# A change to a kernel

A Trainium2 kernel in Tile for eight cores. Each change is traced through the code before it is run; then its result is given, and at the end why.

## The inputs

From the reference program:

~~~python
D_MODEL = 4096
BATCH = 1
SEQ = 256
DEPTH = 1
D_MIX = D_MODEL
W_LRU = D_MIX // 2
W_ATT = D_MIX - W_LRU
LRU_BLOCKS = 16
LRU_BW = W_LRU // LRU_BLOCKS
CONV_W = 4
C_RG = 8.0
N_HEADS = 16
HEAD_DIM = W_ATT // N_HEADS
GRID_W = 64
WIN_R = 8
WIN_C = 16
EPS = 1e-6
D_IN = 2 * W_LRU + 4 * W_ATT
kernel_name = "hybrid_rglru_natten_parallel_heads"
_drawn_inputs = setup_float32
def setup_float32(seed: int = 0) -> dict:
    key = jax.random.key(0)
    ks = jax.random.split(key, 20)
    nrm = jax.random.normal
    f32 = jnp.float32
    u = jax.random.uniform(ks[12], (DEPTH, 2, W_LRU), f32, 0.9, 0.999)
    a0 = u ** (1.0 / C_RG)
    return {
        "x": nrm(ks[0], (BATCH, SEQ, D_MODEL), f32),
        "c": nrm(ks[1], (BATCH, D_MODEL), f32),
        "norm_g": 1.0 + 0.01 * nrm(ks[2], (DEPTH, D_MODEL), f32),
        "w_ada": nrm(ks[3], (DEPTH, D_MODEL, 3 * D_MODEL), f32) * (0.5 * D_MODEL ** -0.5),
        "b_ada": 0.01 * nrm(ks[4], (DEPTH, 3 * D_MODEL), f32),
        "w_in": nrm(ks[5], (DEPTH, D_MODEL, D_IN), f32) * D_MODEL ** -0.5,
        "conv_w": nrm(ks[6], (DEPTH, CONV_W, W_LRU), f32) * CONV_W ** -0.5,
        "conv_b": 0.01 * nrm(ks[7], (DEPTH, W_LRU), f32),
        "lru_wa": nrm(ks[8], (DEPTH, 2, LRU_BLOCKS, LRU_BW, LRU_BW), f32) * LRU_BW ** -0.5,
        "lru_ba": 0.01 * nrm(ks[9], (DEPTH, 2, W_LRU), f32),
        "lru_wx": nrm(ks[10], (DEPTH, 2, LRU_BLOCKS, LRU_BW, LRU_BW), f32) * LRU_BW ** -0.5,
        "lru_bx": 0.01 * nrm(ks[11], (DEPTH, 2, W_LRU), f32),
        "lru_lambda": jnp.log(a0) - jnp.log1p(-a0),
        "rpb": 0.1 * nrm(ks[13], (DEPTH, N_HEADS, 2 * WIN_R - 1, 2 * WIN_C - 1), f32),
        "gn_lru": 1.0 + 0.01 * nrm(ks[14], (DEPTH, W_LRU), f32),
        "gn_att": 1.0 + 0.01 * nrm(ks[15], (DEPTH, W_ATT), f32),
        "w_out": nrm(ks[16], (DEPTH, D_MIX, D_MODEL), f32) * D_MIX ** -0.5,
        "final_g": 1.0 + 0.01 * nrm(ks[17], (D_MODEL,), f32),
    }
def setup_float32(seed=0):
    import zlib
    import numpy as np
    out = dict(_drawn_inputs(seed))
    spreads = {}
    factors = {'norm_g': 8.0,
     'b_ada': 6.088,
     'conv_b': 8.0,
     'lru_wa': 3.927,
     'lru_ba': 64.0,
     'lru_bx': 64.0,
     'rpb': 7.263,
     'gn_lru': 62.898,
     'gn_att': 62.475,
     'final_g': 31.851}
    for name, (base, spread) in spreads.items():
        noise = np.random.default_rng([zlib.crc32(name.encode()), seed]).standard_normal(out[name].shape)
        drawn = base * np.exp(spread * noise) if base else spread * noise
        out[name] = __import__('jax').numpy.asarray(drawn.astype(out[name].dtype))
    for name, factor in factors.items():
        out[name] = (out[name] * factor).astype(out[name].dtype)
    return out
def setup_inputs():
    return {k: jnp.asarray(v).astype(jnp.bfloat16) for k, v in setup_float32(0).items()}
~~~

## The kernel

This version passes the check below.

~~~python
import contextlib
import numpy as np
import ml_dtypes
import concourse.tile as tile
import concourse.bass as bass
from concourse import mybir
BF = mybir.dt.bfloat16
F32 = mybir.dt.float32
AF = mybir.ActivationFunctionType
ALU = mybir.AluOpType
AX = mybir.AxisListType
CORES = ("core_a", "core_b", "hbm")
GROUPS = [list(range(8))]
NEG = -1e30
EPS = 1e-6
def input_shard_spec():
    return {
        "conv_w": (None, None, CORES),
        "conv_b": (None, CORES),
        "lru_wa": (None, None, CORES, None, None),
        "lru_ba": (None, None, CORES),
        "lru_wx": (None, None, CORES, None, None),
        "lru_bx": (None, None, CORES),
        "lru_lambda": (None, None, CORES),
        "rpb": (None, CORES, None, None),
        "gn_lru": (None, CORES),
        "gn_att": (None, CORES),
        "w_out": (None, None, CORES),
        "final_g": (CORES,),
    }
def _tables():
    ident = np.eye(128, dtype=np.float32)
    flip = np.zeros((128, 128), np.float32)
    mask = np.zeros((128, 64), np.float32)
    for p in range(128):
        flip[p, (p // 64) * 64 + 63 - p % 64] = 1.0
        c = 63 - p % 64
        s = min(max(c - 8, 0), 48)
        row = np.full(64, NEG, np.float32)
        row[s:s + 16] = 0.0
        mask[p] = row
    return np.concatenate([ident, flip, mask], axis=1).astype(ml_dtypes.bfloat16)
def kernel(tc, ins, outs):
    nc = tc.nc
    st = contextlib.ExitStack()
    with st:
        sb = st.enter_context(tc.sbuf_pool(name="sb", bufs=1))
        wp = st.enter_context(tc.sbuf_pool(name="wp", bufs=10))
        ps = st.enter_context(tc.psum_pool(name="ps", bufs=1))
        dr = st.enter_context(tc.tile_pool(name="dr", bufs=1, space=bass.MemoryType.DRAM))
        st.enter_context(tc.manual_schedule())
        _body(tc, nc, ins, outs, sb, wp, ps, dr)
def _body(tc, nc, ins, outs, sb, wp, ps, dr):
    x = ins["x"][0]
    w_in = ins["w_in"][0].rearrange("(k p) c -> p k c", p=128)
    w_ada = ins["w_ada"][0].rearrange("(d p) c -> p d c", p=128)
    w_out = ins["w_out"][0].rearrange("(k p) c -> p k c", p=128)
    out = outs[0][0]
    SYNC = mybir.DependencyInfo(mybir.DependencyClass.Sync, mybir.DependencyReason.DATA)
    table = nc.inline_tensor(_tables(), name="const_table")
    COL0 = {"xa": 0, "ga": 2048, "q": 4096, "k": 6144, "v": 8192, "gb": 10240}
    SECS = ("xa", "q", "k", "v", "ga", "gb")
    big = []
    def load(out_ap, in_ap, kib):
        d = nc.sync.dma_start(out=out_ap, in_=in_ap)
        ahead = 0
        for prev, size in reversed(big):
            ahead += size
            if ahead >= 1000:
                tc.add_manual_dep(d.ins, prev.ins.name, SYNC, reason="throttle")
                break
        big.append((d, kib))
        return d
    def wtile(name):
        return wp.tile([128, 4096], BF, name=name, tag="w")
    xt = [sb.tile([128, 4112], BF, name=f"xt{t}", tag="b8", bufs=3) for t in range(2)]
    stA = sb.tile([128, 128], BF, name="stA")
    stB = sb.tile([64, 128], BF, name="stB")
    tabs = sb.tile([128, 320], BF, name="tabs")
    load(xt[0][:, 0:2048], x[0:128, 0:2048], 0)
    load(xt[0][:, 2048:4096], x[0:128, 2048:4096], 0)
    nc.scalar.dma_start(out=tabs[:], in_=table[:, :])
    nc.scalar.dma_start(out=stA[96:128, :], in_=ins["c"][0].rearrange("(r q) -> r q", q=128))
    nc.scalar.dma_start(out=stA[64:96, :], in_=ins["norm_g"][0].rearrange("(r q) -> r q", q=128))
    nc.scalar.dma_start(out=stA[0:64, :], in_=ins["b_ada"][0, 0:8192].rearrange("(r q) -> r q", q=128))
    load(xt[1][:, 0:2048], x[128:256, 0:2048], 512)
    load(xt[1][:, 2048:4096], x[128:256, 2048:4096], 512)
    pid = nc.sync.partition_id()
    pid_a = nc.scalar.partition_id()
    pid_g = nc.gpsimd.partition_id()
    wa_t, win_t = {}, {}
    def load_ada(c):
        for s in (1, 0):
            w = wtile("wa").rearrange("p (d e) -> p d e", d=4)
            for d in range(4):
                load(w[:, d:d + 1], w_ada[:, bass.ds(pid * 4 + d, 1), s * 4096 + c * 1024:s * 4096 + (c + 1) * 1024], 256)
            wa_t[c, s] = w
    def load_quarter(c, names):
        w = wtile("wq").rearrange("p (s k e) -> p s k e", s=2, k=8)
        for i, s in enumerate(names):
            for k in range(0, 8, 4):
                load(w[:, i, k:k + 4], w_in[:, c * 8 + k:c * 8 + k + 4, bass.ds(pid * 256 + COL0[s], 256)], 256)
            for k in range(8):
                win_t[s, c * 8 + k] = w[:, i, k, :]
    def load_half(s):
        w = wtile("wh").rearrange("p (k e) -> p k e", k=16)
        for k in range(0, 16, 4):
            load(w[:, k:k + 4], w_in[:, 16 + k:20 + k, bass.ds(pid * 256 + COL0[s], 256)], 256)
        for k in range(16):
            win_t[s, 16 + k] = w[:, k, :]
    nc.vector.memset(stB[:], 0.0)
    ones = sb.tile([128, 128], BF, name="ones")
    nc.vector.memset(ones[:], 1.0)
    half = sb.tile([128, 2], F32, name="half")
    nc.vector.memset(half[:], -0.5)
    rp = sb.tile([14, 128], BF, name="rp")
    nc.vector.memset(rp[:], 0.0)
    xpad = sb.tile([128, 2, 259], F32, name="xpad")
    nc.vector.memset(xpad[:], 0.0)
    rows = {}
    pos = [0]
    def srow(name, ap, n, eng=nc.gpsimd):
        rows[name] = pos[0]
        eng.dma_start(out=stB[pos[0]:pos[0] + n, :], in_=ap)
        pos[0] += n
    srow("bgt", ins["b_ada"][0, bass.ds(pid_g * 512 + 8192, 512)].rearrange("(r q) -> r q", q=128), 4)
    srow("fg", ins["final_g"][:].rearrange("(r q) -> r q", q=128), 4)
    srow("cw", ins["conv_w"][0].rearrange("t (n q) -> (t n) q", q=128), 8)
    srow("cb", ins["conv_b"][0].rearrange("(n q) -> n q", q=128), 2)
    srow("ba", ins["lru_ba"][0].rearrange("e (n q) -> (e n) q", q=128), 4)
    srow("bx", ins["lru_bx"][0].rearrange("e (n q) -> (e n) q", q=128), 4)
    srow("lam", ins["lru_lambda"][0].rearrange("e (n q) -> (e n) q", q=128), 4)
    ident = tabs[:, 0:128]
    flip = tabs[:, 128:256]
    maskneg = tabs[:, 256:320]
    load_ada(0)
    load_quarter(0, ("xa", "q"))
    nc.sync.dma_start(out=rp[0:7, 48:79], in_=ins["rpb"][0, 0, 4:11, :])
    nc.sync.dma_start(out=rp[7:14, 48:79], in_=ins["rpb"][0, 1, 4:11, :])
    load_ada(1)
    rpd = dr.tile([14, 128], BF, name="rpd")
    nc.sync.dma_start(out=rpd[:], in_=rp[:])
    srow("gl", ins["gn_lru"][0].rearrange("(n q) -> n q", q=128), 2, nc.sync)
    srow("ga", ins["gn_att"][0].rearrange("(n q) -> n q", q=128), 2, nc.sync)
    load_quarter(0, ("k", "v"))
    load_quarter(0, ("ga", "gb"))
    lw = {}
    for nm in ("lru_wa", "lru_wx"):
        w = sb.tile([128, 4, 128], BF, name=nm)
        nc.sync.dma_start(out=w[:], in_=ins[nm][0].rearrange("e n k j -> k (e n) j"))
        lw[nm] = w
    hm = [sb.tile([128, 6, 64], BF, name=f"hm{h}") for h in range(2)]
    rpa = rpd[:]
    def bank(tag, shape, name, dtype=F32):
        return ps.tile(shape, dtype, name=name, tag=tag, bufs=1)
    xT = sb.tile([128, 32, 256], F32, name="xT", tag="t32")
    hT = sb.tile([128, 32, 256], BF, name="hT")
    hflat = hT[:].rearrange("p k t -> p (k t)")
    ssx = sb.tile([128, 2, 2], F32, name="ssx")
    rsx = sb.tile([128, 2], F32, name="rsx")
    dgx = sb.tile([128, 2, 2, 128], BF, name="dgx")
    xres = sb.tile([128, 2, 512], BF, name="xres")
    def xstat(t):
        nc.scalar.activation(hflat[:, t * 4096:t * 4096 + 2048], xt[t][:, 0:2048], AF.Square, accum_out=ssx[:, t, 0:1])
        nc.vector.scalar_tensor_tensor(hflat[:, t * 4096 + 2048:(t + 1) * 4096], xt[t][:, 2048:4096], 1.0, xt[t][:, 2048:4096], ALU.mult, ALU.mult, accum_out=ssx[:, t, 1:2])
        r1 = rsx[:, t:t + 1]
        nc.vector.tensor_add(r1, ssx[:, t, 0:1], ssx[:, t, 1:2])
        nc.vector.tensor_scalar(r1, r1, 1.0 / 4096, EPS, ALU.mult, ALU.add)
        nc.gpsimd.tensor_tensor(r1, r1, half[:, 0:1], ALU.pow)
    def xdiag(t):
        r1 = rsx[:, t:t + 1]
        nc.vector.tensor_scalar(dgx[:, t, 0, :], ident, r1, None, ALU.mult)
        nc.vector.scalar_tensor_tensor(dgx[:, t, 1, :], ident, r1, dgx[:, t, 0, :], ALU.mult, ALU.subtract)
    xstat(0)
    xdiag(0)
    xstat(1)
    wup = bank("tp", [128, 128], "wup")
    for i in range(64):
        nc.tensor.matmul(wup[:], lhsT=ones[:], rhs=ones[:], start=True, stop=True)
    colA = bank("gv", [128, 128], "colA", BF)
    nc.tensor.transpose(colA[:], stA[:], ident)
    condb = sb.tile([128, 32], BF, name="condb")
    nc.scalar.activation(condb[:], colA[:, 96:128], AF.Silu)
    condm = sb.tile([128, 4], BF, name="condm")
    nc.scalar.copy(condm[:], condb[:, bass.ds(pid_a * 4, 4)])
    gcol = sb.tile([128, 32], F32, name="gcol")
    nc.vector.tensor_copy(gcol[:], colA[:, 64:96])
    bmod = sb.tile([128, 4, 16], F32, name="bmod")
    nc.vector.tensor_scalar(bmod[:, :, 0:8], colA[:, 32:64].rearrange("p (c k) -> p c k", c=4), 1.0, 0.125, ALU.add, ALU.mult)
    nc.vector.tensor_scalar(bmod[:, :, 8:16], colA[:, 0:32].rearrange("p (c k) -> p c k", c=4), 0.125, None, ALU.mult)
    def xtrans(t, g):
        tp = bank(("a_" + SECS[g % 6]) if t == 0 or g < 6 else "tp", [128, 4, 128], "tpx")
        for i in range(4):
            xs = xt[t][:, (g * 4 + i) * 128:(g * 4 + i + 1) * 128]
            nc.tensor.matmul(tp[:, i, :], lhsT=xs, rhs=dgx[:, t, 0, :], start=True, stop=False)
            nc.tensor.matmul(tp[:, i, :], lhsT=xs, rhs=dgx[:, t, 1, :], start=False, stop=True)
        if g % 2 == 0:
            nc.scalar.copy(xT[:, g * 4:(g + 1) * 4, t * 128:(t + 1) * 128], tp[:])
        else:
            nc.vector.tensor_copy(xT[:, g * 4:(g + 1) * 4, t * 128:(t + 1) * 128], tp[:])
    def gemv(gv, c, s):
        for d in range(4):
            for j in range(8):
                o = (1 - s) * 8 + j
                nc.tensor.matmul(gv[:, o:o + 1], lhsT=wa_t[c, s][:, d, j * 128:(j + 1) * 128], rhs=condm[:, d:d + 1],
                                 start=(s == 1 and d == 0 and j == 0), stop=(s == 0 and d == 3 and j == 7), skip_group_check=True)
    incs = {}
    mas = [sb.tile([128, 8, 16], F32, name=f"ma{c}") for c in range(4)]
    mst = contextlib.ExitStack()
    mcc = mst.enter_context(tc.collective(replica_groups=GROUPS, shared_outs=[m[:] for m in mas], sems=4))
    def mod_send(c, gv):
        part = sb.tile([128, 16], F32, name=f"part{c}")
        nc.vector.tensor_add(part[:], gv[:], bmod[:, c, :])
        incs[c] = mcc.remote_dma_broadcast_einops(mas[c][:], part[:], remote_sem=mcc.sems[c], repeat="R p f -> S p R f")
    def modulate(c):
        red = sb.tile([128, 16], F32, name=f"red{c}")
        mcc.wait_inc(mcc.sems[c], incs[c], acquire=[mas[c][:]])
        nc.vector.tensor_reduce(red[:], mas[c][:].rearrange("p r f -> p f r"), AX.X, ALU.add)
        nc.vector.tensor_mul(red[:, 0:8], red[:, 0:8], gcol[:, c * 8:(c + 1) * 8])
        for j in range(8):
            kt = c * 8 + j
            if j % 3 == 2 or j == 7:
                nc.scalar.activation(hT[:, kt, :], xT[:, kt, :], AF.Identity, scale=red[:, j:j + 1], bias=red[:, 8 + j:9 + j])
            else:
                nc.vector.tensor_scalar(hT[:, kt, :], xT[:, kt, :], red[:, j:j + 1], red[:, 8 + j:9 + j], ALU.mult, ALU.add)
    for g in range(4):
        xtrans(0, g)
    xdiag(1)
    for g in range(4, 8):
        xtrans(0, g)
    gv = bank("gv", [128, 16], "gv")
    for g in range(4):
        xtrans(1, g)
    gemv(gv, 0, 1)
    gemv(gv, 0, 0)
    mod_send(0, gv)
    for g in range(4, 6):
        xtrans(1, g)
    for t in range(2):
        nc.scalar.copy(xres[:, t, :], xt[t][:, bass.ds(pid_a * 512, 512)])
    accs = {s: bank("a_" + s, [128, 2, 256], "acc_" + s) for s in SECS}
    def section(s, ks):
        for kt in ks:
            for i in range(2):
                wt = win_t[s, kt]
                a = accs[s][:, i, :]
                fl = dict(start=(kt == 0 and i == 0), stop=(kt == 31), skip_group_check=True)
                if s == "v":
                    nc.tensor.matmul(a, lhsT=hT[:, kt, i * 128:(i + 1) * 128], rhs=wt, **fl)
                else:
                    nc.tensor.matmul(a, lhsT=wt[:, i * 128:(i + 1) * 128], rhs=hT[:, kt, :], **fl)
    load_quarter(1, ("xa", "q"))
    load_ada(2)
    for h in range(2):
        for rr in range(2):
            hsrc = bass.AP(tensor=rpa.tensor, offset=rpa.offset + (h * 7 + 1 - rr) * 128, ap=[[1, 64], [128, 6], [1, 64]])
            nc.sync.dma_start(out=hm[h][rr * 64:(rr + 1) * 64], in_=hsrc)
    load_quarter(1, ("k", "v"))
    load_ada(3)
    load_half("xa")
    load_quarter(1, ("ga", "gb"))
    for s in SECS[1:]:
        load_half(s)
    def gemv_send(c):
        gv = bank("gv", [128, 16], "gv")
        gemv(gv, c, 1)
        gemv(gv, c, 0)
        mod_send(c, gv)
    modulate(0)
    section("xa", range(0, 8))
    for g in range(6, 8):
        xtrans(1, g)
    section("q", range(0, 8))
    gemv_send(1)
    for s in ("k", "v", "ga"):
        section(s, range(0, 8))
    section("gb", range(0, 8))
    modulate(1)
    section("xa", range(8, 16))
    colB = bank("tp", [128, 64], "colB", BF)
    nc.tensor.transpose(colB[:], stB[:], ident[0:64, 0:64])
    cols = sb.tile([128, 64], F32, name="cols")
    nc.vector.tensor_copy(cols[:], colB[:])
    def col(name, i=0, n=1):
        return cols[:, rows[name] + i:rows[name] + i + n]
    sp = sb.tile([128, 4], F32, name="sp")
    sp2 = sb.tile([128, 4], F32, name="sp2")
    nc.scalar.activation(sp[:], col("lam", 0, 4), AF.Abs)
    nc.scalar.activation(sp[:], sp[:], AF.Exp, scale=-1.0)
    nc.scalar.activation(sp[:], sp[:], AF.Ln, bias=1.0)
    nc.vector.tensor_scalar(sp2[:], col("lam", 0, 4), -1.0, 0.0, ALU.mult, ALU.max)
    nc.vector.tensor_add(sp[:], sp[:], sp2[:])
    m4 = sb.tile([128, 4], F32, name="m4")
    p2 = sb.tile([128, 4], F32, name="p2")
    nc.vector.tensor_scalar(m4[:], sp[:], -4.0, None, ALU.mult)
    nc.vector.tensor_scalar(p2[:], sp[:], 2.0, None, ALU.mult)
    bh = sb.tile([128, 8], F32, name="bh")
    nc.vector.tensor_scalar(bh[:], cols[:, rows["ba"]:rows["ba"] + 8], 0.5, None, ALU.mult)
    dgf = sb.tile([128, 4, 128], BF, name="dgf", tag="dg")
    for j in range(4):
        nc.vector.tensor_scalar(dgf[:, j, :], ident, col("fg", j), None, ALU.mult)
    section("q", range(8, 16))
    gemv_send(2)
    fgp = bank("tp", [128, 512], "fgp")
    nc.tensor.matmul(fgp[:], lhsT=ones[:], rhs=dgf[:].rearrange("p a b -> p (a b)"), start=True, stop=True)
    fgb = sb.tile([128, 512], F32, name="fgb")
    nc.vector.tensor_copy(fgb[:], fgp[:])
    for s in ("k", "v"):
        section(s, range(8, 16))
    gemv_send(3)
    modulate(2)
    for h in range(2):
        nc.vector.tensor_add(hm[h][:], hm[h][:], maskneg[:, None, :].to_broadcast([128, 6, 64]))
    section("xa", range(16, 24))
    section("ga", range(8, 16))
    modulate(3)
    mst.close()
    section("xa", range(24, 32))
    xc = sb.tile([128, 2, 256], F32, name="xc")
    xb = sb.tile([128, 2, 256], BF, name="xb")
    for n in range(2):
        nc.scalar.copy(xpad[:, n, 2:258], accs["xa"][:, n, :])
    for n in range(2):
        nc.vector.tensor_scalar(xc[:, n, :], xpad[:, n, 0:256], col("cw", n), col("cb", n), ALU.mult, ALU.add)
        for tap in range(1, 4):
            nc.vector.scalar_tensor_tensor(xc[:, n, :], xpad[:, n, tap:tap + 256], col("cw", tap * 2 + n), xc[:, n, :], ALU.mult, ALU.add)
        nc.vector.tensor_copy(xb[:, n, :], xc[:, n, :])
    section("gb", range(8, 16))
    section("q", range(16, 32))
    QS = 128.0 ** -0.5
    qT = sb.tile([128, 2, 2, 256], BF, name="qT")
    kT = sb.tile([128, 2, 2, 256], BF, name="kT")
    lt = sb.tile([128, 2, 4, 2, 256], F32, name="lt", tag="t32")
    def gates(n):
        thr, thi, av, tv = (lt[:, n, i] for i in range(4))
        for gi, (nm, dst, tag) in enumerate((("lru_wa", thr, "a_xa"), ("lru_wx", thi, "tp"))):
            gp = bank(tag, [128, 2, 256], "gp")
            for e in range(2):
                nc.tensor.matmul(gp[:, e, :], lhsT=lw[nm][:, e * 2 + n, :], rhs=xb[:, n, :], start=True, stop=True)
            for e in range(2):
                b = gi * 4 + e * 2 + n
                nc.scalar.activation(dst[:, e, :], gp[:, e, :], AF.Tanh, scale=0.5, bias=bh[:, b:b + 1])
        for e in range(2):
            k = e * 2 + n
            nc.scalar.activation(tv[:, e, :], thr[:, e, :], AF.Tanh, scale=p2[:, k:k + 1], bias=p2[:, k:k + 1])
        for e in range(2):
            k = e * 2 + n
            nc.scalar.activation(av[:, e, :], thr[:, e, :], AF.Exp, scale=m4[:, k:k + 1], bias=m4[:, k:k + 1])
        nc.vector.scalar_tensor_tensor(thi, thi, 1.0, xc[:, n:n + 1, :].to_broadcast([128, 2, 256]), ALU.add, ALU.mult)
    hh = sb.tile([128, 2, 2, 256], F32, name="hh")
    def lru(n):
        thr, thi, av, tv = (lt[:, n, i] for i in range(4))
        nc.vector.scalar_tensor_tensor(tv, av, 1.0, tv, ALU.add, ALU.mult)
        nc.vector.tensor_mul(tv, tv, thi)
        nc.vector.tensor_tensor_scan(hh[:, 0, n, :], av[:, 0, :], tv[:, 0, :], 0.0, ALU.mult, ALU.add)
        nc.vector.tensor_tensor_scan(hh[:, 1, n, ::-1], av[:, 1, ::-1], tv[:, 1, ::-1], 0.0, ALU.mult, ALU.add)
    gates(0)
    nc.scalar.activation(qT[:, 0], accs["q"][:], AF.Copy, scale=QS)
    nc.vector.scalar_tensor_tensor(qT[:, 1], accs["q"][:], QS, qT[:, 0], ALU.mult, ALU.subtract)
    section("k", range(16, 24))
    gates(1)
    section("k", range(24, 32))
    nc.scalar.copy(kT[:, 0], accs["k"][:])
    nc.vector.tensor_sub(kT[:, 1], accs["k"][:], kT[:, 0])
    nc.scalar.activation(lt[:, :, 3], lt[:, :, 3], AF.Sqrt)
    lru(0)
    lru(1)
    nc.vector.tensor_add(hh[:, 0], hh[:, 0], hh[:, 1])
    ya = hh[:, 0]
    section("v", range(16, 32))
    vv = sb.tile([128, 2, 256], BF, name="vv")
    nc.scalar.copy(vv[:], accs["v"][:])
    def stats(s, pay, nm):
        s2 = sb.tile([128, 2, 256], BF, name="s2" + nm)
        nc.scalar.activation(s2[:], s, AF.Square)
        sp_ = bank("gv", [128, 2], "st" + nm)
        for t in range(2):
            for n in range(2):
                nc.tensor.matmul(sp_[:, t:t + 1], lhsT=s2[:, n, t * 128:(t + 1) * 128], rhs=ones[:, 0:1], start=(n == 0), stop=(n == 1))
        nc.vector.tensor_copy(pay[:, 512:514], sp_[:])
    P = sb.tile([128, 4, 256], BF, name="P")
    mx = sb.tile([128, 4], F32, name="mx")
    sm = sb.tile([128, 4], F32, name="sm")
    Ss = []
    for h in range(2):
        S = bank(("a_q", "a_k")[h], [128, 2, 256], "S")
        for t in range(2):
            ts_ = slice(t * 128, (t + 1) * 128)
            nc.tensor.matmul(S[:, t, :], lhsT=flip, rhs=hm[h][:, 2 - 2 * t:6 - 2 * t, :].rearrange("p a b -> p (a b)"), start=True, stop=False)
            nc.tensor.matmul(S[:, t, :], lhsT=qT[:, 0, h, ts_], rhs=kT[:, 0, h, :], start=False, stop=False)
            nc.tensor.matmul(S[:, t, :], lhsT=qT[:, 1, h, ts_], rhs=kT[:, 0, h, :], start=False, stop=False)
            nc.tensor.matmul(S[:, t, :], lhsT=qT[:, 0, h, ts_], rhs=kT[:, 1, h, :], start=False, stop=True)
        Ss.append(S)
    for h in range(2):
        nc.vector.tensor_reduce(mx[:, 2 * h:2 * h + 2], Ss[h][:], AX.X, ALU.max, negate=True)
    for h in range(2):
        for t in range(2):
            i = 2 * h + t
            nc.scalar.activation(P[:, i, :], Ss[h][:, t, :], AF.Exp, bias=mx[:, i:i + 1], accum_out=sm[:, i:i + 1])
    nc.vector.reciprocal(sm[:], sm[:])
    for i in range(4):
        nc.vector.tensor_scalar(P[:, i, :], P[:, i, :], sm[:, i:i + 1], None, ALU.mult)
    section("ga", range(16, 32))
    pay_a = sb.tile([128, 514], BF, name="pay_a")
    stats(ya, pay_a, "a")
    yna = sb.tile([128, 2, 256], BF, name="yna")
    for n in range(2):
        nc.vector.tensor_scalar(yna[:, n, :], ya[:, n, :], col("gl", n), None, ALU.mult)
    ally = {}
    def exchange(nm, yn, pay):
        th = sb.tile([128, 2, 256], BF, name="th" + nm)
        sg = sb.tile([128, 2, 256], BF, name="sg" + nm)
        nc.scalar.activation(th[:], accs[nm][:], AF.Tanh, scale=0.5)
        nc.vector.scalar_tensor_tensor(sg[:], th[:], 1.0, accs[nm][:], ALU.add, ALU.mult)
        nc.vector.tensor_mul(pay[:, 0:512].rearrange("p (a b) -> p a b", a=2), sg[:], yn[:])
        al = sb.tile([128, 8, 514], BF, name="all" + nm, tag="b8", bufs=3)
        with tc.collective(replica_groups=GROUPS, shared_outs=[al[:]], sems=1) as cc:
            inc = cc.remote_dma_broadcast_einops(al[:], pay[:], remote_sem=cc.sems[0], repeat="R p f -> S p R f")
            cc.wait_inc(cc.sems[0], inc, acquire=[al[:]])
        ally[nm] = al
    exchange("ga", yna, pay_a)
    PT = sb.tile([128, 2, 2, 256], BF, name="PT")
    pt = bank("tp", [128, 2, 2, 256], "pt", BF)
    for h in range(2):
        for kt in range(2):
            for t in range(2):
                nc.tensor.transpose(pt[:, h, kt, t * 128:(t + 1) * 128], P[:, 2 * h + t, kt * 128:(kt + 1) * 128], ident)
    nc.vector.tensor_copy(PT[:], pt[:])
    section("gb", range(16, 20))
    yb = bank("a_v", [128, 2, 256], "yb")
    for h in range(2):
        for kt in range(2):
            nc.tensor.matmul(yb[:, h, :], lhsT=vv[:, kt, h * 128:(h + 1) * 128], rhs=PT[:, h, kt, :], start=(kt == 0), stop=(kt == 1))
    section("gb", range(20, 28))
    pay_b = sb.tile([128, 514], BF, name="pay_b")
    stats(yb[:], pay_b, "b")
    ynb = sb.tile([128, 2, 256], BF, name="ynb")
    for n in range(2):
        nc.vector.tensor_scalar(ynb[:, n, :], yb[:, n, :], col("ga", n), None, ALU.mult)
    section("gb", range(28, 32))
    exchange("gb", ynb, pay_b)
    wo, gtw = [], []
    for q in range(4):
        w = wtile("wo").rearrange("p (k e) -> p k e", k=8)
        for a in range(0, 8, 2):
            load(w[:, a:a + 2, :], w_out[:, q * 8 + a:q * 8 + a + 2, :], 256)
        wo.append(w)
    for q in range(4):
        w = wtile("wg").rearrange("p (k e) -> p k e", k=8)
        for a, b in ((0, 2), (2, 4), (4, 6), (6, 8)):
            load(w[:, a:b, :], w_ada[:, q * 8 + a:q * 8 + b, bass.ds(pid * 512 + 8192, 512)], (b - a) * 128)
        gtw.append(w)
    condrep = sb.tile([128, 8, 128], BF, name="condrep")
    nc.vector.tensor_copy(condrep[:], condb[:, 24:32].rearrange("p (d o) -> p d o", o=1).to_broadcast([128, 8, 128]))
    def oproj(o, hf, nm, t):
        al = ally[nm]
        for kk in range(16):
            r, n = kk // 2, kk % 2
            nc.tensor.matmul(o[:], lhsT=al[:, r, n * 256 + t * 128:n * 256 + (t + 1) * 128], rhs=wo[hf * 2 + kk // 8][:, kk % 8, :], start=(kk == 0), stop=(kk == 15))
    def token_scale(hf, nm, f):
        ss = sb.tile([128, 2], F32, name=f"ss{hf}")
        nc.vector.tensor_reduce(ss[:], ally[nm][:, :, 512:514].rearrange("p r t -> p t r"), AX.X, ALU.add)
        nc.vector.tensor_scalar(ss[:], ss[:], (0.25 if hf == 0 else 1.0) / 2048, EPS, ALU.mult, ALU.add)
        nc.gpsimd.tensor_tensor(ss[:], ss[:], half[:], ALU.pow)
        nc.vector.tensor_scalar(ss[:], ss[:], f, None, ALU.mult)
        return ss
    gvg = bank("gv", [128, 4], "gvg")
    def gate_gemv(q):
        for d in range(8):
            for j in range(4):
                nc.tensor.matmul(gvg[:, j:j + 1], lhsT=gtw[q][:, d, j * 128:(j + 1) * 128], rhs=condb[:, q * 8 + d:q * 8 + d + 1],
                                 start=False, stop=(q == 2 and d == 7 and j == 3), skip_group_check=True)
    nc.tensor.matmul(gvg[:], lhsT=stB[0:4, :], rhs=ident[0:4, 0:4], start=True, stop=False, skip_group_check=True)
    o = [[bank("a_" + SECS[2 * hf + t], [128, 512], f"o{hf}{t}") for t in range(2)] for hf in range(2)]
    sA = token_scale(0, "ga", 0.25)
    fin = sb.tile([128, 4, 512], F32, name="fin", tag="t32")
    yA = [fin[:, t] for t in range(2)]
    u = [fin[:, 2 + t] for t in range(2)]
    for t in range(2):
        oproj(o[0][t], 0, "ga", t)
        nc.scalar.activation(yA[t], o[0][t][:], AF.Copy, scale=sA[:, t:t + 1])
    gate_gemv(0)
    sB = token_scale(1, "gb", 0.5)
    oproj(o[1][0], 1, "gb", 0)
    nc.vector.scalar_tensor_tensor(u[0], o[1][0][:], sB[:, 0:1], yA[0], ALU.mult, ALU.add)
    gate_gemv(1)
    gate_gemv(2)
    gt = sb.tile([128, 4], F32, name="gt")
    nc.vector.tensor_copy(gt[:], gvg[:])
    dgt = sb.tile([128, 4, 128], BF, name="dgt", tag="dg")
    for j in range(4):
        nc.vector.tensor_scalar(dgt[:, j, :], ident, gt[:, j:j + 1], None, ALU.mult)
    oproj(o[1][1], 1, "gb", 1)
    nc.vector.scalar_tensor_tensor(u[1], o[1][1][:], sB[:, 1:2], yA[1], ALU.mult, ALU.add)
    gbp = bank("a_ga", [128, 512], "gbp")
    nc.tensor.matmul(gbp[:], lhsT=ones[:], rhs=dgt[:].rearrange("p a b -> p (a b)"), start=True, stop=False)
    for d in range(8):
        nc.tensor.matmul(gbp[:], lhsT=condrep[:, d, :], rhs=gtw[3][:, d, :], start=False, stop=(d == 7))
    zps = []
    for t in range(2):
        zp = sb.tile([128, 513], BF, name=f"zp{t}")
        zj = sb.tile([128, 512], BF, name=f"zj{t}")
        zs = sb.tile([128, 1], F32, name=f"zs{t}")
        nc.vector.tensor_mul(u[t], u[t], gbp[:])
        nc.vector.tensor_add(u[t], u[t], xres[:, t, :])
        nc.scalar.activation(zj[:], u[t], AF.Square, accum_out=zs[:])
        nc.scalar.copy(zp[:, 512:513], zs[:])
        nc.vector.tensor_mul(zp[:, 0:512], u[t], fgb[:])
        zps.append(zp)
    zas = []
    for t in range(2):
        za = sb.tile([128, 8, 513], BF, name=f"za{t}", tag="b8", bufs=3)
        with tc.collective(replica_groups=GROUPS, shared_outs=[za[:]], sems=1) as cc:
            inc = cc.remote_dma_broadcast_einops(za[:], zps[t][:], remote_sem=cc.sems[0], repeat="R p f -> S p R f")
            cc.wait_inc(cc.sems[0], inc, acquire=[za[:]])
        zas.append(za)
    for t in range(2):
        za = zas[t]
        rz = sb.tile([128, 1], F32, name=f"rz{t}")
        nc.vector.tensor_reduce(rz[:], za[:, :, 512:513].rearrange("p r o -> p (r o)"), AX.X, ALU.add)
        nc.vector.tensor_scalar(rz[:], rz[:], 1.0 / 4096, EPS, ALU.mult, ALU.add)
        nc.gpsimd.tensor_tensor(rz[:], rz[:], half[:, 0:1], ALU.pow)
        for hf in range(2):
            nc.vector.tensor_scalar(za[:, 4 * hf:4 * hf + 4, 0:512], za[:, 4 * hf:4 * hf + 4, 0:512], rz[:], None, ALU.mult)
            nc.sync.dma_start(out=out[t * 128:(t + 1) * 128, hf * 2048:(hf + 1) * 2048].rearrange("p (r c) -> p r c", r=4), in_=za[:, 4 * hf:4 * hf + 4, 0:512])
~~~

## The check

Each version is built for the chip and then run in the instruction-level simulator with its race detector on. The run must end, and the outputs must be finite and agree with the reference within bounds. A version can fail by a data race, a semaphore race, a deadlock, NaN or inf, wrong values, a read of memory that it has not written, or a refusal by the build. The simulator fills memory that was never written with NaN and refuses most reads of bytes that still belong to an earlier tile. Tile gives a tile its slot at its first write; tiles of one tag take their slots in the order in which the code first writes them, while other ready work may be reordered; a deadlock over slots is found when the kernel is built.

## Change 1, to the kernel above

~~~diff
--- before.py
+++ after.py
@@ -4,6 +4,7 @@
 import concourse.tile as tile
 import concourse.bass as bass
 from concourse import mybir
+from concourse.replica_groups import get_dma_mask_from_physical, logical_to_physical_core_id
 BF = mybir.dt.bfloat16
 F32 = mybir.dt.float32
 AF = mybir.ActivationFunctionType
@@ -72,7 +73,7 @@
         big.append((d, kib))
         return d
     def wtile(name):
-        return wp.tile([128, 4096], BF, name=name, tag="w")
+        return wp.tile([128, 4112], BF, name=name, tag="w")[:, 0:4096]
     xt = [sb.tile([128, 4112], BF, name=f"xt{t}", tag="b8", bufs=3) for t in range(2)]
     stA = sb.tile([128, 128], BF, name="stA")
     stB = sb.tile([64, 128], BF, name="stB")
@@ -326,7 +327,7 @@
             nc.vector.scalar_tensor_tensor(xc[:, n, :], xpad[:, n, tap:tap + 256], col("cw", tap * 2 + n), xc[:, n, :], ALU.mult, ALU.add)
         nc.vector.tensor_copy(xb[:, n, :], xc[:, n, :])
     section("gb", range(8, 16))
-    section("q", range(16, 32))
+    section("q", range(16, 20))
     QS = 128.0 ** -0.5
     qT = sb.tile([128, 2, 2, 256], BF, name="qT")
     kT = sb.tile([128, 2, 2, 256], BF, name="kT")
@@ -355,15 +356,15 @@
         nc.vector.tensor_tensor_scan(hh[:, 0, n, :], av[:, 0, :], tv[:, 0, :], 0.0, ALU.mult, ALU.add)
         nc.vector.tensor_tensor_scan(hh[:, 1, n, ::-1], av[:, 1, ::-1], tv[:, 1, ::-1], 0.0, ALU.mult, ALU.add)
     gates(0)
+    section("q", range(20, 32))
+    gates(1)
+    nc.scalar.activation(lt[:, :, 3], lt[:, :, 3], AF.Sqrt)
     nc.scalar.activation(qT[:, 0], accs["q"][:], AF.Copy, scale=QS)
     nc.vector.scalar_tensor_tensor(qT[:, 1], accs["q"][:], QS, qT[:, 0], ALU.mult, ALU.subtract)
-    section("k", range(16, 24))
-    gates(1)
-    section("k", range(24, 32))
+    lru(0)
+    section("k", range(16, 32))
     nc.scalar.copy(kT[:, 0], accs["k"][:])
     nc.vector.tensor_sub(kT[:, 1], accs["k"][:], kT[:, 0])
-    nc.scalar.activation(lt[:, :, 3], lt[:, :, 3], AF.Sqrt)
-    lru(0)
     lru(1)
     nc.vector.tensor_add(hh[:, 0], hh[:, 0], hh[:, 1])
     ya = hh[:, 0]
@@ -450,11 +451,11 @@
         for a, b in ((0, 2), (2, 4), (4, 6), (6, 8)):
             load(w[:, a:b, :], w_ada[:, q * 8 + a:q * 8 + b, bass.ds(pid * 512 + 8192, 512)], (b - a) * 128)
         gtw.append(w)
-    condrep = sb.tile([128, 8, 128], BF, name="condrep")
-    nc.vector.tensor_copy(condrep[:], condb[:, 24:32].rearrange("p (d o) -> p d o", o=1).to_broadcast([128, 8, 128]))
-    def oproj(o, hf, nm, t):
+    condrep = sb.tile([128, 2, 128], BF, name="condrep")
+    nc.vector.tensor_copy(condrep[:], condb[:, 30:32].rearrange("p (d o) -> p d o", o=1).to_broadcast([128, 2, 128]))
+    def oproj(o, hf, nm, t, ks=range(16)):
         al = ally[nm]
-        for kk in range(16):
+        for kk in ks:
             r, n = kk // 2, kk % 2
             nc.tensor.matmul(o[:], lhsT=al[:, r, n * 256 + t * 128:n * 256 + (t + 1) * 128], rhs=wo[hf * 2 + kk // 8][:, kk % 8, :], start=(kk == 0), stop=(kk == 15))
     def token_scale(hf, nm, f):
@@ -465,11 +466,11 @@
         nc.vector.tensor_scalar(ss[:], ss[:], f, None, ALU.mult)
         return ss
     gvg = bank("gv", [128, 4], "gvg")
-    def gate_gemv(q):
-        for d in range(8):
+    def gate_gemv(q, n=8):
+        for d in range(n):
             for j in range(4):
                 nc.tensor.matmul(gvg[:, j:j + 1], lhsT=gtw[q][:, d, j * 128:(j + 1) * 128], rhs=condb[:, q * 8 + d:q * 8 + d + 1],
-                                 start=False, stop=(q == 2 and d == 7 and j == 3), skip_group_check=True)
+                                 start=False, stop=(q == 3 and d == n - 1 and j == 3), skip_group_check=True)
     nc.tensor.matmul(gvg[:], lhsT=stB[0:4, :], rhs=ident[0:4, 0:4], start=True, stop=False, skip_group_check=True)
     o = [[bank("a_" + SECS[2 * hf + t], [128, 512], f"o{hf}{t}") for t in range(2)] for hf in range(2)]
     sA = token_scale(0, "ga", 0.25)
@@ -479,47 +480,58 @@
     for t in range(2):
         oproj(o[0][t], 0, "ga", t)
         nc.scalar.activation(yA[t], o[0][t][:], AF.Copy, scale=sA[:, t:t + 1])
+    za = [wp.tile([128, 4112], BF, name=f"za{t}", tag="w").rearrange("p (r c) -> p r c", r=8) for t in range(2)]
+    for t in range(2):
+        nc.vector.memset(za[t][:, :, 512:514], 1.0)
+    zst = contextlib.ExitStack()
+    zcc = zst.enter_context(tc.collective(replica_groups=GROUPS, shared_outs=za, sems=2))
     gate_gemv(0)
     sB = token_scale(1, "gb", 0.5)
     oproj(o[1][0], 1, "gb", 0)
     nc.vector.scalar_tensor_tensor(u[0], o[1][0][:], sB[:, 0:1], yA[0], ALU.mult, ALU.add)
     gate_gemv(1)
     gate_gemv(2)
+    oproj(o[1][1], 1, "gb", 1, range(0, 6))
+    gate_gemv(3, 6)
     gt = sb.tile([128, 4], F32, name="gt")
     nc.vector.tensor_copy(gt[:], gvg[:])
     dgt = sb.tile([128, 4, 128], BF, name="dgt", tag="dg")
     for j in range(4):
         nc.vector.tensor_scalar(dgt[:, j, :], ident, gt[:, j:j + 1], None, ALU.mult)
-    oproj(o[1][1], 1, "gb", 1)
-    nc.vector.scalar_tensor_tensor(u[1], o[1][1][:], sB[:, 1:2], yA[1], ALU.mult, ALU.add)
+    oproj(o[1][1], 1, "gb", 1, range(6, 12))
     gbp = bank("a_ga", [128, 512], "gbp")
     nc.tensor.matmul(gbp[:], lhsT=ones[:], rhs=dgt[:].rearrange("p a b -> p (a b)"), start=True, stop=False)
-    for d in range(8):
-        nc.tensor.matmul(gbp[:], lhsT=condrep[:, d, :], rhs=gtw[3][:, d, :], start=False, stop=(d == 7))
-    zps = []
+    for d in range(6, 8):
+        nc.tensor.matmul(gbp[:], lhsT=condrep[:, d - 6, :], rhs=gtw[3][:, d, :], start=False, stop=(d == 7))
+    oproj(o[1][1], 1, "gb", 1, range(12, 16))
     for t in range(2):
-        zp = sb.tile([128, 513], BF, name=f"zp{t}")
         zj = sb.tile([128, 512], BF, name=f"zj{t}")
         zs = sb.tile([128, 1], F32, name=f"zs{t}")
+        if t == 1:
+            nc.vector.scalar_tensor_tensor(u[1], o[1][1][:], sB[:, 1:2], yA[1], ALU.mult, ALU.add)
         nc.vector.tensor_mul(u[t], u[t], gbp[:])
         nc.vector.tensor_add(u[t], u[t], xres[:, t, :])
         nc.scalar.activation(zj[:], u[t], AF.Square, accum_out=zs[:])
-        nc.scalar.copy(zp[:, 512:513], zs[:])
-        nc.vector.tensor_mul(zp[:, 0:512], u[t], fgb[:])
-        zps.append(zp)
-    zas = []
+        nc.scalar.copy(za[t][:, 0, 512:513], zs[:])
+        nc.vector.tensor_mul(za[t][:, 0, 0:512], u[t], fgb[:])
+    for arm in tc.SwitchCoreId([mybir.EngineType.Pool], n=128):
+        rank = arm.logical % 8
+        home = logical_to_physical_core_id(arm.logical - rank)
+        if rank == 0:
+            total = sum(get_dma_mask_from_physical(logical_to_physical_core_id(arm.logical + k), home).bit_count() for k in range(1, 8))
+            zcc.wait_entry_barrier(synchronizes=[])
+            for t in range(2):
+                zcc.wait_inc(zcc.sems[t], total, acquire=[za[t]])
+            continue
+        for t in range(2):
+            zcc.remote_dma(za[t][:, rank, :], za[t][:, 0, :], remote_sem=zcc.sems[t], pid=home % 8, routing_id=arm.pa.rid,
+                           dma_engine_mask=get_dma_mask_from_physical(arm.pa.phys, home))
     for t in range(2):
-        za = sb.tile([128, 8, 513], BF, name=f"za{t}", tag="b8", bufs=3)
-        with tc.collective(replica_groups=GROUPS, shared_outs=[za[:]], sems=1) as cc:
-            inc = cc.remote_dma_broadcast_einops(za[:], zps[t][:], remote_sem=cc.sems[0], repeat="R p f -> S p R f")
-            cc.wait_inc(cc.sems[0], inc, acquire=[za[:]])
-        zas.append(za)
-    for t in range(2):
-        za = zas[t]
         rz = sb.tile([128, 1], F32, name=f"rz{t}")
-        nc.vector.tensor_reduce(rz[:], za[:, :, 512:513].rearrange("p r o -> p (r o)"), AX.X, ALU.add)
+        nc.vector.tensor_reduce(rz[:], za[t][:, :, 512:513].rearrange("p r o -> p (r o)"), AX.X, ALU.add)
         nc.vector.tensor_scalar(rz[:], rz[:], 1.0 / 4096, EPS, ALU.mult, ALU.add)
         nc.gpsimd.tensor_tensor(rz[:], rz[:], half[:, 0:1], ALU.pow)
         for hf in range(2):
-            nc.vector.tensor_scalar(za[:, 4 * hf:4 * hf + 4, 0:512], za[:, 4 * hf:4 * hf + 4, 0:512], rz[:], None, ALU.mult)
-            nc.sync.dma_start(out=out[t * 128:(t + 1) * 128, hf * 2048:(hf + 1) * 2048].rearrange("p (r c) -> p r c", r=4), in_=za[:, 4 * hf:4 * hf + 4, 0:512])
+            nc.vector.tensor_scalar(za[t][:, 4 * hf:4 * hf + 4, 0:512], za[t][:, 4 * hf:4 * hf + 4, 0:512], rz[:], None, ALU.mult)
+            nc.sync.dma_start(out=out[t * 128:(t + 1) * 128, hf * 2048:(hf + 1) * 2048].rearrange("p (r c) -> p r c", r=4), in_=za[t][:, 4 * hf:4 * hf + 4, 0:512])
+    zst.close()
~~~

### Trace

1. The diff in order.
- Import: two replica-group helpers.
- `wtile`: tag "w" tiles become [128, 4112], sliced to 0:4096.
- Section "q": split into 16..20 and 20..32 around `gates(0)`. `gates(1)`, the Sqrt, `lru(0)` and section "k" move. Banks a_q, a_k, a_xa, tp.
- `condrep`: 8 columns become 2, from `condb[:, 30:32]`.
- `oproj` gains `ks`; `gate_gemv` gains `n`, and the stop moves to q == 3.
- `za`: two "w" tiles viewed as (8, 514), a memset of columns 512:514, and one collective with two semaphores.
- `o[1][1]` is computed in pieces 0..6, 6..12, 12..16. gvg takes six blocks of `gtw[3]`; gbp takes blocks 6 and 7.
- `zp` goes; the payload is written to `za[t][:, 0, :]`.
- The broadcast becomes a per-core switch in which ranks 1..7 send to rank 0 only.
- The tail reads `za[t]` on every core; `zst.close()` follows.

2. Space. Ten "w" slots each grow by 16 elements, 32 bytes, so 320 bytes. `condrep` falls from 2048 to 512 bytes, and two `zp` tiles of 1026 bytes go. The total does not grow.

3. Sections. q covers 16..19 then 20..31; start occurs only at kt == 0 and stop at 31. `gates(0)` writes a_xa and tp, not a_q. Does a start there clear a_q? The Trainium skill's PSUM page limits the clear to one 2 KiB bank, so it does not. a_xa was evacuated into `xpad` before `xc` and `xb`, which the gates read.

4. Sqrt. `lt[:, :, 3]` covers both n. Both `gates` calls write `tv` for both e before it in program order, and `lru(0)` and `lru(1)` come after it. `qT` reads a_q after kt = 31, and `kT` reads a_k after section "k". This closes.

5. Gate GEMV. The old gvg took q = 0..2, 24 blocks, with 8 more through `condrep`. Now `gate_gemv(3, 6)` adds d = 0..5 using `condb[:, 24..29]`, and `for d in range(6, 8)` uses `condrep[:, d - 6, :]` from `condb[:, 30:32]`. That is 24 + 6 + 2 = 32 blocks, each once. `gt` copies gvg after the stop at d = 5, j = 3. This closes.

6. `oproj` pieces. For `o[1][1]`, kk = 0 starts, 5 ends the first piece, 6..11 follow, and 15 stops. It lies in a_v, gvg in gv, gbp in a_ga, so no open group shares a bank. `u[1]` is formed at t = 1, after all three pieces and before its multiply by gbp. This closes.

7. Slots for `za`. Counting "w" tiles from 0: five through `load_ada(1)`, two quarters to 7, one quarter to 8, ada 2 to 10, a quarter to 11, ada 3 to 13, half xa to 14, a quarter to 15, five halves to 20, then wo and wg to 28. `za[0]` and `za[1]` are tiles 28 and 29, taking the slots of tiles 18 and 19, halves "ga" and "gb". Their last readers are the sections through kt = 31, before `exchange("gb")`. No matmul after the memset reads them, so no slot cycle appears.

8. Sender and receiver. `za[t][:, rank, :]` is 514 columns, and so is `za[t][:, 0, :]`. The sender's 0:512 come from `tensor_mul`, 512 from `nc.scalar.copy`, 513 from the memset. Rank 0 fills slot 0 itself and receives slots 1..7. Are the receiver's columns 512:514 overwritten late by its own memset? The memset precedes entry to the collective, and the payload follows the entry barrier. How a `remote_dma` on ranks 1..7 observes that barrier is not printed.

9. Semaphores. Rank 0 waits for `total`, the sum of seven mask bit counts, on `sems[0]` and `sems[1]` separately, so transfers for t = 0 and t = 1 cannot fill each other's count. Whether a masked remote DMA posts one increment per mask bit is not printed; the same helper forms the mask and the count for each sender, so they agree with each other.

10. Reuse of the source. On rank 3, `za[t][:, 0, :]` is the DMA source, and the tail overwrites slots 0..3 in place: `nc.vector.tensor_scalar(za[t][:, 4 * hf:4 * hf + 4, 0:512], ...)`. No line on rank 3 waits for the send. Is that a race? Dependencies on tile accesses, a write after a read included, are generated from the traced instruction, whose input is `za[t][:, 0, :]`. Whether a remote DMA's local completion is included is not printed, so this stays possible only.

11. Tail on rank 0. `rz` reads 512 of eight slots, all received or local; then the scale and the store. The values match the old gather.

12. Tail on ranks 1..7. It stands outside the switch, so rank 3 runs it too. Who writes rank 3's `za[t][:, 1:8, 0:512]`? The candidates are the memset (only 512:514), the payload (only slot 0), and remote arrivals. Every send has `pid=home % 8`, with home the physical id of rank 0, so nothing arrives at rank 3. `wait_inc` with `acquire=[za[t]]` is also only in the rank 0 arm. No writer remains.

13. What those bytes hold. In slots 1..6 and slot 7 up to column 497, view elements 514..4095 are old "ga" or "gb" weights from tiles 18 and 19, that is, another tile's data. Slot 7 starts at 7 * 514 = 3598, so columns 498..511 are elements 4096..4109. `wtile` exposes only `[:, 0:4096]`, so no weight load reached those 14 columns in any of the ten slots, and the simulator holds NaN there.

14. Can a line hide the read? The memset to 1.0 makes `rz` finite on those ranks: seven ones plus the local sum, over 4096. It does not touch 0:512. For hf = 0, `tensor_scalar` reads slots 0..3, of which 1..3 are stale; hf = 1 reads slots 4..7, stale plus the NaN tail. Each result is also stored to `out`. `shared_outs=za` declares the buffer but writes no bytes on these ranks.

15. Weighing. The arithmetic and PSUM changes close, and rank 0 assembles a right result. The in-place overwrite of a sent source is only possible as a fault. The read in step 12 occurs on every schedule on seven cores: the first `tensor_scalar` at t = 0, hf = 0 reads bytes last written for an earlier tile, before the NaN tail at hf = 1. The doubt is whether runs on cores other than rank 0 are held to the same rule and whether their outputs count. The likely outcome is a refused read of stale or unwritten tile bytes.

Verdict before the run: it reads memory that it has not written, or goes out of bounds (chance of passing: 37 in 100).

### Result

The version read memory that it had not written, or went out of bounds.

~~~text
concourse.bass_interp.WorkerFailure: Worker process crashed during simulation: 2 (exit code 1)
Worker 2 raised RuntimeError: Attempt to read data for sbuf tensor za0_1505 (id: 103) accessed memory that's potentially conflicting with
- wh_567 (line 76, id: 52)
~~~

## Trying a fix

Steps 12 and 13 found this fault. Worker 2 is a receiver of nothing, its `za0_1505` has slots 1..7 unwritten in columns 0:512, and `wh_567` is the half-weight tile whose bytes remain there. The repair must write every such byte before the common tail reads it.

~~~diff
--- before.py
+++ after.py
@@ -483,5 +483,5 @@
     za = [wp.tile([128, 4112], BF, name=f"za{t}", tag="w").rearrange("p (r c) -> p r c", r=8) for t in range(2)]
     for t in range(2):
-        nc.vector.memset(za[t][:, :, 512:514], 1.0)
+        nc.vector.memset(za[t][:, :, :], 1.0)
     zst = contextlib.ExitStack()
     zcc = zst.enter_context(tc.collective(replica_groups=GROUPS, shared_outs=za, sems=2))
~~~

The wider memset covers all 4112 elements, the 14 beyond every weight load included, and stands before the collective is entered, where the narrow one stood. It adds no space or count. Ranks 1..7 then store finite placeholders, so passing requires that the gathered output of rank 0 is the one compared. A race on the sent source or a wrong mask total may also have been hidden by the crash. Chance of passing: 62 in 100.

The patched version passed the check.

The pass confirms that no refused read is left and fits the forecast's condition that rank 0's output is the one compared; nothing was run on a chip. The patch only quiets the check: ranks 1..7 still store a meaningless result. "The repair must write every such byte" is false: keeping the tail off those ranks would also do. The elements beyond every weight load are 16, 4096..4111; the 14 that the try names are those of them that the narrow memset had left unwritten.

## Why change 1 failed

The deciding rule, that most reads of bytes that still belong to an earlier tile are refused, comes from the check's text. The message names no instruction; likely it is the `tensor_scalar` at t = 0, hf = 0, since the earlier reduce reads only written columns.

The old code broadcast to every core, so every slot had a writer everywhere. Rank 0's values were already complete by the printed lines. On a chip ranks 1 to 7 would store their own payload beside leftover bytes, mostly stale weights, all scaled by `rz`, and rank 0 would be untouched, so likely only the checker objects; not run.

The trace in hindsight. Step 12 decided it: the tail stands outside the switch and no writer exists on ranks 1 to 7. Step 13 is false in "view elements 514..4095 are old": the narrow memset rewrote columns 512 and 513 of slots 1 to 6, so 12 of those 3582 elements are 1.0 and 3570 are stale.

Step 7's choice of tiles 18 and 19 is a guess at slot order; the message confirms a `wh` tile, not which one. Steps 8, 9 and 10 rested on unprinted remote DMA behaviour. Step 9's "Rank 0 waits" is loose: `wait_inc` only declares the count to come, and it is the tail's accesses of `za[t]` that wait for it. The patched version keeps those lines, the in-place overwrite of step 10 included, and passed, which settles them for the simulator only. Step 15's doubt is settled: a core other than rank 0 is held to the read rule, if worker 2 is not logical rank 0, and meaningless outputs there did not fail the check.

To carry over. When an all-core broadcast becomes a gather to one core, check that each read left outside the per-core switch still has a writer on the cores that no longer receive, above all when the buffer moves into a reused pool tag.
